# A change to a kernel

A Trainium2 kernel in Tile. Each change is traced through the code before it is run; then its result is given, and at the end why.

## The inputs

From the reference program:

~~~python
D_MODEL = 2048
BATCH = 1
SEQ = 256
DEPTH = 2
N_A_LAYERS = DEPTH // 2
N_B_LAYERS = DEPTH - N_A_LAYERS
EPS = 1e-6
GLA_HEADS = 4
GLA_KEY_DIM = D_MODEL // 2
GLA_VAL_DIM = D_MODEL
GLA_HEAD_K = GLA_KEY_DIM // GLA_HEADS
GLA_HEAD_V = GLA_VAL_DIM // GLA_HEADS
GLA_GATE_RANK = 16
GLA_GATE_NORMALIZER = 16.0
GLA_CHUNK = 64
MOBA_HEADS = 16
MOBA_HEAD_DIM = D_MODEL // MOBA_HEADS
MOBA_BLOCK = 256
MOBA_TOPK = 3
MOBA_Q_CHUNK = 32
REL_BUCKETS = 32
REL_MAX_DISTANCE = 128
FFN_HIDDEN = ((8 * D_MODEL // 3 + 255) // 256) * 256
CONV_WIDTH = 3
kernel_name = "yoco_gla_moba_convffn_t5bias"
_drawn_inputs = setup_inputs
def setup_inputs(seed: int = 0) -> dict:
    key = jax.random.key(seed)
    ks = jax.random.split(key, 21)
    f32 = jnp.float32
    def nrm(k, shape, scale):
        return jax.random.normal(k, shape, f32) * scale
    def gain(k, shape):
        return 1.0 + 0.02 * jax.random.normal(k, shape, f32)
    D, KD, VD, R = D_MODEL, GLA_KEY_DIM, GLA_VAL_DIM, GLA_GATE_RANK
    HD = MOBA_HEADS * MOBA_HEAD_DIM
    F = FFN_HIDDEN
    return {
        "x": nrm(ks[0], (BATCH, SEQ, D), 1.0),
        "gla_norm": gain(ks[1], (N_A_LAYERS, D)),
        "gla_w_in": nrm(ks[2], (N_A_LAYERS, D, 2 * KD + 2 * VD), D ** -0.5),
        "gla_gk_w1": nrm(ks[3], (N_A_LAYERS, D, R), D ** -0.5),
        "gla_gk_w2": nrm(ks[4], (N_A_LAYERS, R, KD), R ** -0.5),
        "gla_gk_b": nrm(ks[5], (N_A_LAYERS, KD), 0.1),
        "gla_o_norm": gain(ks[6], (N_A_LAYERS, GLA_HEAD_V)),
        "gla_w_out": nrm(ks[7], (N_A_LAYERS, VD, D), VD ** -0.5),
        "kv_norm": gain(ks[8], (D,)),
        "kv_w": nrm(ks[9], (D, 2 * HD), D ** -0.5),
        "k_norm_w": gain(ks[10], (MOBA_HEAD_DIM,)),
        "moba_norm": gain(ks[11], (N_B_LAYERS, D)),
        "moba_w_q": nrm(ks[12], (N_B_LAYERS, D, HD), D ** -0.5),
        "moba_q_norm": gain(ks[13], (N_B_LAYERS, MOBA_HEAD_DIM)),
        "moba_w_out": nrm(ks[14], (N_B_LAYERS, HD, D), HD ** -0.5),
        "rel_bias": nrm(ks[15], (REL_BUCKETS, MOBA_HEADS), 0.2),
        "ffn_norm": gain(ks[16], (DEPTH, D)),
        "ffn_w_up": nrm(ks[17], (DEPTH, D, 2 * F), D ** -0.5),
        "ffn_conv_w": nrm(ks[18], (DEPTH, CONV_WIDTH, 2 * F), CONV_WIDTH ** -0.5),
        "ffn_conv_b": nrm(ks[19], (DEPTH, 2 * F), 0.02),
        "ffn_w_down": nrm(ks[20], (DEPTH, F, D), F ** -0.5),
    }
def setup_inputs(seed=0):
    import zlib
    import numpy as np
    out = dict(_drawn_inputs(seed))
    spreads = {}
    factors = {'gla_o_norm': 4.389,
     'kv_norm': 8.0,
     'k_norm_w': 8.0,
     'moba_norm': 8.0,
     'moba_q_norm': 8.0,
     'ffn_norm': 3.051,
     'ffn_conv_b': 3.02,
     'rel_bias': 3.101}
    for name, (base, spread) in spreads.items():
        noise = np.random.default_rng([zlib.crc32(name.encode()), seed]).standard_normal(out[name].shape)
        drawn = base * np.exp(spread * noise) if base else spread * noise
        out[name] = __import__('jax').numpy.asarray(drawn.astype(out[name].dtype))
    for name, factor in factors.items():
        out[name] = (out[name] * factor).astype(out[name].dtype)
    return out
~~~

## The kernel

This version passes the check below. Parts that the changes do not touch are left out, as marked.

~~~python
import math
from contextlib import ExitStack, nullcontext
import concourse.bass as bass
import concourse.tile as tile
from concourse import mybir
from concourse._compat import with_exitstack
F32 = mybir.dt.float32
F32R = mybir.dt.float32r
I32 = mybir.dt.int32
AF = mybir.ActivationFunctionType
OP = mybir.AluOpType
AX = mybir.AxisListType
PSUM = bass.MemoryType.PSUM
DRAM = bass.MemoryType.DRAM
D = 2048
S = 256
KT = D // 128
NP = KT // 2
KD = 1024
VD = 2048
GH = 4
HV = VD // GH
MH = 16
F = 5632
FT = F // 128
EPS = 1e-6
NEG = -3.0e38
C_GN, C_KVN, C_MN, C_FN, C_ON, C_KN, C_QN, C_CW = 0, 16, 32, 48, 80, 84, 85, 86
C_CB = C_CW + 2 * 3 * 2 * FT
NC_COLS = C_CB + 2 * 2 * FT
def _order(text):
    words = text.replace("|", " ").split()
    return [(int(k.rstrip("+")), k.endswith("+")) for k in words], len(text.split("|")[1].split())
EARLY = (1, 3, 5, 7, 9, 11, 13)
ORDERS = {
    "go": [_order("0 1+ 2 3+ 4 | 5 6 7"), _order("0 2 1+ 3+ 4 | 5 6 7")],
    "dn0": [_order("0 2 4 6 8 1+ 10 3+ 12 5+ 14 7+ 16 9+ 17 11+ 13+ 18 15+ | 19 20 21"),
            _order("0 2 4 1+ 6 3+ 8 5+ 10 7+ 12 9+ 14 11+ 13+ 16 15+ 18 17+ 19 | 20 21")],
    "mo": [_order("0 2 1+ 3+ 4 | 5 6 7"), _order("0 2 1+ 3+ 4 | 5 6 7")],
    "dn1": [_order("0 2 4 6 8 1+ 10 3+ 12 5+ 14 7+ 16 9+ 17 11+ 13+ 18 15+ | 19 20 21"),
            _order("0 1+ 2 3+ 4 5+ 6 7+ 8 9+ 10 11+ 12 13+ 14 15+ 16 17+ 18+ | 19 20 21")],
    "k": [_order("0 1+ 2 3+ 4+ | 5 6 7")],
    "mq": [_order("0 1 2+ 3 4 | 5 6 7")],
    "up": [_order("0 1 2 3+ 4 5+ | 6 7")] + [_order("0 1 2 3+ 4 | 5 6 7")] * 4,
    "g": [_order("0 2 5 1+ 3+ 4+ | 6 7")],
}
DIRECT = ("k", "mq", "g", "up")
BLOCKS = (0, 4, 8, 12, 16)
GROUPS = [j for j in range(FT // 2) if j not in BLOCKS and j - 1 not in BLOCKS]
TURNS = ((0, (1, 2)), (0, (1, 2)), (1, (0, 1)), (1, (0, 1)), (1, (1, 2)), (1, (1, 2)))
class WeightStream:
    AHEAD = 2
    def __init__(self, tc, raw, parts):
        self.tc, self.nc, self.raw, self.parts = tc, tc.nc, raw, parts
        self.chunks, self.halves = [], []
        self.tiles, self.split = {}, {}
        self.n_dma = self.n_split = 0
        self.cuts, self.lead, self.deep, self.free = {}, {}, set(), set()
        self.sums, self.slot, self.first = {}, None, []
        self.latest = []
    def add(self, w, g, cols):
        for c0 in range(0, cols, 2048):
            n = min(2048, cols - c0)
            for o in range(0, n, 1024):
                self.halves.append((len(self.chunks), o, "plain"))
            self.chunks.append((w, g, c0, n))
    def add_quads(self, w, g, order, deep, free):
        first = len(self.halves)
        for i, (_, seven) in enumerate(order[0]):
            c = len(self.chunks)
            self.halves += ([(c, 0, "b11"), (c, 1024, "wide"), (c, 0, "t13"), (c, 0, "t24")] if seven else
                            [(c, 0, "wide"), (c, 1024, "wide")])
            self.chunks.append((w, g, 2048 * i, 2048))
        if deep:
            self.deep.update(range(first, len(self.halves)))
        if free:
            self.free.update(range(first, len(self.halves)))
    def _dma(self, upto):
        while self.n_dma < min(upto, len(self.chunks)):
            w, g, c0, n = self.chunks[self.n_dma]
            t = self.raw.tile([128, 2048], F32, name="wraw")
            for a, b in self.cuts.get(self.n_dma, ((0, n),)):
                rows = w[g, 128 * c0:128 * (c0 + n)].rearrange("(p c) -> p c", p=128)
                self.nc.sync.dma_start(t[:, a:b], rows[:, a:b])
                for job in self.lead.get((self.n_dma, a), ()):
                    job()
            self.tiles[self.n_dma] = t
            self.n_dma += 1
    def _sums(self, c):
        V, src = self.nc.vector, self.tiles[c]
        t13, t24 = (self.slot([128, 1024], F32, k) for k in ("t13", "t24"))
        V.tensor_sub(t13, src[:, 512:1536], src[:, 0:1024])
        V.tensor_add(t24[:, :512], t13[:, 512:], src[:, :512])
        V.tensor_sub(t24[:, 512:], src[:, 1536:], t24[:, :512])
        self.sums[c] = {"t13": t13, "t24": t24}
    def behind(self):
        stack = ExitStack()
        for ins in self.latest:
            stack.enter_context(self.tc.issue_after(ins))
        return stack
    def in_order(self, n, engine):
        return self.tc.issue_after(self.latest[engine]) if n not in self.free and self.latest else nullcontext()
    def prefetch(self, i):
        nc = self.nc
        while self.n_split < len(self.halves):
# ... lines 106 to 109 left out
            self._dma(c + 1)
            for c_, _, kind_ in self.halves[n:n + (5 if n in self.deep else 3)]:
                if kind_ == "b11" and c_ not in self.sums:
                    self._dma(c_ + 1)
                    self._sums(c_)
            src = self.sums[c][kind] if kind in ("t13", "t24") else self.tiles[c][:, o:o + 1024]
            if kind == "b11":
                src = src[:, :512]
            if kind != "plain" and n % 4 == 3 or n in self.deep and n % 2:
                hi, lo = self.slot([128, 1024], F32R, "whi"), self.slot([128, 1024], F32R, "wlo")
            else:
                hi = self.parts.tile([128, 1024], F32R, name="whi")
                lo = self.parts.tile([128, 1024], F32R, name="wlo")
            for a, b in ((0, 512), (512, 1024)) if n < 2 else ((0, src.shape[1]),):
                with self.tc.issue_after(self.first[min(n, 1)]) if n + a else nullcontext():
                    with self.in_order(n, 0):
                        one = nc.scalar.copy(hi[:, a:b], src[:, a:b])
                with self.in_order(n, 1):
                    two = nc.vector.tensor_sub(lo[:, a:b], src[:, a:b], hi[:, a:b].bitcast(F32))
                self.latest = [one.ins, two.ins]
            self.split[n] = (hi, lo)
            self.n_split += 1
            if kind == "t24":
                del self.sums[c]
            if kind == "wide" and o == 1024 or kind == "plain" and (
                    self.n_split == len(self.halves) or self.halves[self.n_split][0] != c):
                del self.tiles[c]
                self._dma(c + 4)
    def get(self, i):
        self.prefetch(i)
        return self.split.pop(i)
@with_exitstack
def trunk(ctx: ExitStack, tc: tile.TileContext, xT, x0g, x_tok, cst, msk, w1p, w2a, w_k, w_qa, w_v2, w_v, w_gs, w_g, w_go,
# ... lines 143 to 145 left out
    V, A, T = nc.vector, nc.scalar, nc.tensor
    keep = ctx.enter_context(tc.tile_pool(name="keep", bufs=1))
    big = ctx.enter_context(tc.tile_pool(name="big", bufs=38))
    raw = ctx.enter_context(tc.tile_pool(name="raw", bufs=3))
    parts = ctx.enter_context(tc.tile_pool(name="parts", bufs=3))
    tmp = ctx.enter_context(tc.tile_pool(name="tmp", bufs=7))
    small = ctx.enter_context(tc.tile_pool(name="small", bufs=2))
    banks = ctx.enter_context(tc.tile_pool(name="banks", bufs=8, space=PSUM))
    dram = ctx.enter_context(tc.tile_pool(name="dram", bufs=1, space=DRAM))
    def slot(shape, dt, name):
        return big.tile(shape, dt, name=name, tag="slot")
    def temp(name, shape=(128, 2, S), dt=F32):
        return tmp.tile(list(shape), dt, name=name, tag="temp")
    def bank(name, shape):
        return banks.tile(list(shape), F32, name=name, tag="bank")
    def accs():
        return [bank(f"acc{t}", (128, 512)) for t in range(2)]
    ws = WeightStream(tc, raw, parts)
    plan = [(w_v2, 1, 16384), (w_v, 2, 8192), (w_k, "k", None), (w_qa, 2, 8192), (w_gs, "g", None), (w_g, 2, 8192), (w_go, "go", None),
            (w_up0s, w_up0, "up"), (w_dn0, "dn0", None),
            (w_mq, (0,), 8192), (w_mqs, "mq", None), (w_mq, (1,), 8192), (w_kk, 4, 8192), (w_kv, 4, 8192), (w_mo, "mo", None),
            (w_up1s, w_up1, "up"), (w_dn1, "dn1", None)]
    for w, groups, cols in plan:
        if cols == "up":
            for J in range(FT // 2):
                if J in BLOCKS:
                    ws.add_quads(w, BLOCKS.index(J), ORDERS["up"][BLOCKS.index(J)], False, False)
                elif J in GROUPS:
                    ws.add(groups, GROUPS.index(J), 8192)
            continue
        if cols is None:
            for g, order in enumerate(ORDERS[groups]):
                ws.add_quads(w, g, order, groups in ("go", "mo"), groups == "mo")
            continue
        for g in range(groups) if isinstance(groups, int) else groups:
            ws.add(w, g, cols)
    ws.slot = slot
    hs = [slot([128, 2, 2, S], F32, f"h{p}") for p in range(NP // 2)]
    h = [hs[p // 2][:, p % 2] for p in range(NP)]
    cs = keep.tile([128, NC_COLS], F32, name="cs")
    mk = keep.tile([128, 256], F32, name="mk")
    ones = keep.tile([128, 128], F32R, name="ones")
    kqw = keep.tile([128, 1], F32, name="kqw")
    mhalf = keep.tile([128, 8], F32, name="mhalf")
# ... lines 190 to 199 left out
    def load_x(p, i=slice(0, 2), queue=nc.sync):
        return queue.dma_start(h[p][:, i], xT[p].rearrange("a (b c) -> a b c", b=2)[:, i])
    begun = A.dma_start(h0[:, 0], x0g)
    with tc.issue_after(begun.ins):
        begun = load_x(0, 1, A)
    with tc.issue_after(begun.ins):
        A.preload_act_table_set("natural_log_exp_and_others")
        load_x(1, queue=A)
    ws.cuts = {0: ((0, 512), (512, 1024), (1024, 2048)), 1: ((0, 1024), (1024, 2048))}
    ws.lead[2, 0] = [lambda: nc.sync.dma_start(cs[:, :C_CW], cst[:, :C_CW])]
    for p, at in ((2, (1, 1024)), (3, (2, 0)), (4, (3, 0)), (5, (4, 0)), (6, (5, 0)), (7, (6, 0))):
        ws.lead.setdefault(at, []).append(lambda p=p: load_x(p))
    w1f = slot([128, KT, 16], F32, "w1f")
    w2s = slot([17, KD], F32, "w2s")
    def load_rest():
        nc.sync.dma_start(w1f.rearrange("a b c -> a (b c)"), w1p)
        nc.sync.dma_start(w2s, w2a)
        nc.sync.dma_start(cs[:, C_CW:], cst[:, C_CW:])
        nc.sync.dma_start(mk, msk)
    def load_rows(c):
        xt.append(slot([128, 2, 512], F32, "xt"))
        nc.sync.dma_start(xt[c], x_tok[:, :, 512 * c:512 * c + 512].rearrange("t p f -> p t f"))
    xt = []
    for c in range(4):
        ws.lead.setdefault((5 + c, 0), []).append(lambda c=c: load_rows(c))
    ws.lead[9, 0] = [load_rest]
    ws._dma(3)
    ident = mk[:, 0:128]
    tri = mk[:, 128:256].bitcast(I32)
    def col(c):
        return gn[:, c - C_GN:c - C_GN + 1] if C_GN <= c < C_GN + KT else cs[:, c:c + 1]
    def make_xw(p, c, name, src):
        x = slot([128, 2, 2 * S], F32R, name)
        for i in range(2):
            n = col(c + 2 * p + i)
            if not ws.first:
                hi = V.tensor_scalar(x[:, i, :S], src[:, i, :], n, None, op0=OP.mult)
            else:
                hi = A.activation(x[:, i, :S], src[:, i, :], AF.Copy, scale=n)
            ws.first.append(hi.ins)
            V.scalar_tensor_tensor(x[:, i, S:], src[:, i, :], n, x[:, i, :S].bitcast(F32),
                                   op0=OP.mult, op1=OP.subtract)
        return x
    def spread_sum(ps, sq):
        halves_ = temp("sum_parts", dt=F32R)
        split(halves_[:, 0], halves_[:, 1], sq)
        for i in range(2):
            T.matmul(ps, ones, halves_[:, i], start=i == 0, stop=i == 1)
    cur = [0]
    later = []
    def after(steps, job):
        later.append((cur[0] + steps, job))
    def step():
        due = [job for at, job in later if at <= cur[0]]
        later[:] = [(at, job) for at, job in later if at > cur[0]]
        for job in due:
            job()
        halves_ = ws.get(cur[0])
        cur[0] += 1
        return halves_
    def gemm_tok(xs, groups=1, evacuate=lambda ps: ps):
        out_ = [accs() for _ in range(groups)]
        for q0 in range(0, KT, 2):
            for ps in out_:
                hi, lo = step()
                for ks in ((0,), (1,)) if cur[0] < 3 and groups > 1 else ((0, 1),):
                    tiles_ = [(q0 + k, t, k * 512) for k in ks for t in range(2)]
                    for x0 in (0, S):
                        for kt, t, c in tiles_:
                            T.matmul(ps[t], xs(kt)[:, x0 + 128 * t:x0 + 128 * t + 128], hi[:, c:c + 512],
                                     start=kt == 0 and x0 == 0, stop=False)
                    for kt, t, c in tiles_:
                        T.matmul(ps[t], xs(kt)[:, 128 * t:128 * t + 128], lo[:, c:c + 512],
                                 start=False, stop=kt == KT - 1)
        got = out_ if groups > 1 else evacuate(out_[0])
        ws.prefetch(cur[0])
        return got
    def behind(job):
        with ws.behind():
            job()
    def combine(k, halves_, into, wait=0):
        (a0, a1), (b0, b1) = halves_
        t = temp("comb", (128, 4, 128))
        V.tensor_add(t[:, 0], a1, b1)
        V.tensor_sub(t[:, 1], t[:, 0], a0)
        V.tensor_sub(t[:, 2], a0, a1)
        V.tensor_sub(t[:, 3], b0, t[:, 1])
        def rounded():
            c = slot([128, 4, 2, 128], F32R, "comb")
            split(c[:, :, 0], c[:, :, 1], t)
            into[k] = c
        if wait:
            after(wait, lambda: behind(rounded))
        else:
            rounded()
    def combine_parts(k, xs, into, wait=0):
        t = temp("whole")
        V.tensor_add(t, xs[k][:, :, :S], xs[k][:, :, S:])
        combine(k, [(t[:, i, :128], t[:, i, 128:]) for i in range(2)], into, wait)
    def combine_late(k, xs, into):
        behind(lambda: combine_parts(k, xs, into, 2))
    def sevens(name):
        return {k for order, _ in ORDERS[name] for k, seven in order if seven}
    def down(name, xs, combos, res, done, jobs, only=None):
        for b, (order, n_tail) in enumerate(ORDERS[name]):
            if only not in (None, b):
                continue
            loaded = (name, b) != ("dn1", 1)
            new = [k for k, seven in order if seven and k not in combos]
            todo = {i: list(js) for i, js in jobs.get(b, {}).items()}
            for k in new:
                at = next(i for i, (k_, _) in enumerate(order) if k_ == k)
                back, make = {"dn": (4, combine_late), "up": (2, combine_late)}.get(name[:2], (2, combine_parts))
                todo.setdefault(max(at - back, 0), []).append(lambda k=k, make=make: make(k, xs, combos))
            p = {}
            left = dict.fromkeys(range(1, 9), 0)
# ... lines 316 to 319 left out
            def prods(*todo, apart=()):
                w = step()
                for n, _, _ in todo:
                    if n not in p:
                        p[n] = bank(f"p{n}", (128, 512))
                turns = [(xi, wi, job) for xi, wi in ((0, 0), (1, 0), (0, 1)) for job in todo]
                if apart:
                    turns.sort(key=lambda turn: apart.index(turn[2][0]))
                for xi, wi, (n, x, f) in turns:
                    left[n] -= 1
                    T.matmul(p[n], x[xi], w[wi][:, 512 * f:512 * f + 512], start=n not in begun, stop=left[n] == 0)
                    begun.add(n)
            def part(k, i, t):
                x = xs[k][:, i, 128 * t:]
                return x[:, :128], x[:, S:S + 128]
            def comb(k, f):
                return combos[k][:, f, 0], combos[k][:, f, 1]
# ... lines 337 to 396 left out
    def rows(xs):
        return lambda kt: xs[kt // 2][:, kt % 2, :]
    def split(dst_hi, dst_lo, src):
        A.copy(dst_hi, src)
        V.tensor_sub(dst_lo, src, dst_hi.bitcast(F32))
    class Norm:
        def __init__(self, c, name, woven=False):
            self.c, self.name, self.is_woven, self.xs = c, name, woven, []
            self.ss = small.tile([128, 2, 4], F32, name="ss_n")
        def operand(self, p, src):
            self.xs.append(make_xw(p, self.c, self.name, src))
        def square(self, t, c, src):
            A.activation(temp("junk", (128, 512)), src, AF.Square, accum_out=self.ss[:, t, c:c + 1])
        def close(self):
            m = small.tile([128, 2], F32, name="m_n")
            self.col = small.tile([128, 2], F32, name="col_n")
            V.tensor_reduce(m, self.ss, axis=AX.X, op=OP.add)
            V.tensor_scalar(m, m, 1.0 / D, EPS, op0=OP.mult, op1=OP.add)
            nc.gpsimd.tensor_tensor(self.col, m, mhalf[:, :2], op=OP.pow)
        def weave(self):
            self.woven = small.tile([128, 2], F32, name="woven_n")
            for t in range(2):
                for i in range(4):
                    q = 2 * (i % 2) + t
                    A.copy(self.woven[32 * i:32 * i + 32, t:t + 1], self.col[32 * q:32 * q + 32, i // 2:i // 2 + 1])
        def spread(self, to):
            d = temp("diag", (128, 2, 128))
            for t in range(2):
                V.tensor_scalar(d[:, t], ident, self.col[:, t:t + 1], None, op0=OP.mult)
            ps = bank("row", (128, S))
            spread_sum(ps, d.rearrange("p a b -> p (a b)"))
            A.copy(to, ps[:to.shape[0]])
# ... lines 429 to 442 left out
    vg = [[slot([128, 2, 512], F32R, f"vg{hd}") for t in range(2)] for hd in range(GH)]
    def split_rows(v, src, scale):
        A.activation(v[:, 0, :], src, AF.Copy, scale=scale)
        V.scalar_tensor_tensor(v[:, 1, :], src, scale, v[:, 0, :].bitcast(F32), op0=OP.mult, op1=OP.subtract)
    def v_out(v, ps, n):
        r0, r1 = (n.col[:, t:t + 1] for t in range(2))
        split_rows(v[0], ps[0], r0)
        A.activation(v[1], ps[1], AF.Copy, scale=r1)
    def mix(out_, v, n, ph, pl, p1):
        vh, vl = v[0][:, 0, n:n + 128], v[0][:, 1, n:n + 128]
        T.matmul(out_, vh, ph, start=True, stop=False)
        T.matmul(out_, vh, pl, start=False, stop=False)
        T.matmul(out_, vl, ph, start=False, stop=False)
        T.matmul(out_[:, 128:], v[1][:, n:n + 128], p1, start=False, stop=True)
    def turned(name, groups, a=4, t=2):
        scratch_ = dram.tile([groups, 4, 32, 4, a * t * 32], F32, name=name)
        def fresh():
            return slot([128, 4, a, t, 32], F32, "z")
        def square(z, src, t):
            V.transpose(z[:, :, :, t].rearrange("p q a c -> p a q c"), src.rearrange("p (a q c) -> p a q c", q=4, c=32))
        def store(g, z):
            nc.gpsimd.dma_start(scratch_[g].rearrange("i r q x -> (i r) (q x)"),
                                z.rearrange("p q a t c -> p (q a t c)"))
        def load(g):
            f = slot([128, 4, a * t * 32], F32, "turned")
            for q in range(4):
                nc.gpsimd.dma_start(f[32 * q:32 * q + 32], scratch_[g][:, :, q].rearrange("i r x -> r i x"))
            return f.rearrange("p i (a t c) -> p a t i c", a=a, t=t)
        def through(g, z, jobs, fetch=2):
            got = {}
            after(1, lambda: store(g, z))
            after(fetch, lambda: got.update(f=load(g)))
            def run(job):
                with ws.behind():
                    job(got["f"])
            for lag, job in jobs:
                after(lag, lambda job=job: run(job))
        return fresh, square, through
    w1s = [slot([128, 8, 128], F32R, f"w1s{i}") for i in range(2)]
# ... lines 482 to 492 left out
    def gate_rank():
        zps = bank("z", (128, 512))
        for kt in range(KT):
            T.matmul(zps, w1s[kt // 8][:, kt % 8, :], xs(kt), start=kt == 0, stop=kt == KT - 1)
        zt, zl = temp("zt", (16, S)), temp("zl", (16, S))
        A.copy(zt, zps[:16, S:])
        A.copy(zl, zps[32:48, :S])
# ... lines 500 to 505 left out
    def gate_logits(hd):
        gp = bank("gk", (128, 2, S))
        for i in range(2):
            T.matmul(gp[:, i, :], w2t[:, (2 * hd + i) * 128:(2 * hd + i + 1) * 128], zst,
                     start=True, stop=True)
        gp = gp.rearrange("p a b -> p (a b)")
        A.activation(la[hd // 2][:, hd % 2], gp, AF.Abs)
        A.activation(ng[hd // 2][:, hd % 2], gp, AF.Relu, scale=-1.0 / 16.0)
    def gate_decay():
        for i in range(2):
            A.activation(la[i], la[i], AF.Exp, scale=-1.0)
        for i in range(2):
            A.activation(la[i], la[i], AF.Ln, bias=1.0)
            V.scalar_tensor_tensor(la[i], la[i], -1.0 / 16.0, ng[i], op0=OP.mult, op1=OP.subtract)
        for hd in range(GH):
            V.tensor_tensor_scan(bt[hd // 2][:, hd % 2], smask, la[hd // 2][:, hd % 2], 0.0, OP.mult, OP.add)
    def gate_split():
        for i in range(2):
            split(w1s[i][:, :, :16], w1s[i][:, :, 32:48], w1f[:, 8 * i:8 * i + 8, :])
        A.copy(w2t[0:17], w2s)
        A.copy(w2t[64:81], w2s)
        V.tensor_sub(w2t[32:49], w2s, w2t[0:17].bitcast(F32))
    def v_gla(hd, ps):
        for t in range(2):
            split_rows(vg[hd][t], ps[t], nrm.col[:, t:t + 1])
    after(18, gate_split)
    after(21, gate_rank)
# ... lines 533 to 539 left out
        after(0, lambda hd=hd, ps=ps: v_gla(hd, ps))
    def chunks(t):
        return t.rearrange("p a (c j) -> p a c j", j=64)
    def tiles(t):
        return t.rearrange("p a (c j) -> p a c j", j=128)
    kie, qq, dec = [], [], []
    def blocks(t):
        return t.rearrange("p (t i c) -> p t i c", t=2, i=4)
    def ordered(name, f, scale):
        w = temp(name)
        for i in range(2):
            A.activation(blocks(w[:, i]), f[:, i], AF.Copy, scale=scale[i] if isinstance(scale, list) else scale)
        return w
    def chunks(t):
        return t.rearrange("p a (c j) -> p a c j", j=64)
    def tiles(t):
        return t.rearrange("p a (c j) -> p a c j", j=128)
    kie, qq, dec = [], [], []
    def keys(hd, f):
        k = ordered("k", f, 1.0)
        b = bcum[hd]
        d = small.tile([128, 2, 4], F32, name="dec", bufs=4)
        last = chunks(b)[:, :, :, 63:64]
        A.activation(d[:, :, :, None], last, AF.Exp)
        ke = slot([128, 2, 2, 2, 128], F32, "kie")
        qk = slot([128, 2, 2 * S], F32, "qq")
        eb = temp("eb")
        A.activation(eb, b, AF.Exp, scale=-1.0)
        V.tensor_mul(ke[:, :, :, 0, :], tiles(k), tiles(eb))
        A.copy(ke[:, :, :, 1, 64:], ke[:, :, :, 0, 64:])
        db = temp("db")
        V.tensor_sub(chunks(db), last.to_broadcast([128, 2, 4, 64]), chunks(b))
        A.activation(db, db, AF.Exp)
        V.tensor_mul(ke[:, :, :, 1, :64], tiles(k)[:, :, :, :64], tiles(db)[:, :, :, :64])
        V.tensor_mul(qk[:, :, 384:448], ke[:, :, 0, 1, :64], d[:, :, 1:2].to_broadcast([128, 2, 64]))
        V.tensor_mul(qk[:, :, 448:512], k[:, :, 64:128], db[:, :, 64:128])
        kie.append(ke)
        qq.append(qk)
        dec.append(d)
    def queries(hd, f):
        q = ordered("q", f, 1.0)
        eb = temp("eb")
        A.activation(eb, bcum[hd], AF.Exp)
        qk = qq[hd]
        V.tensor_mul(qk[:, :, :S], q, eb)
        A.copy(qk[:, :, 256:320], qk[:, :, 128:192])
        V.tensor_mul(qk[:, :, 320:384], qk[:, :, 192:256], dec[hd][:, :, 2:3].to_broadcast([128, 2, 64]))
    def evacuated(ps, scale):
        z = fresh()
        for t in range(2):
            tok = temp("tok", (128, 512))
            A.activation(tok, ps[t], AF.Copy, scale=scale[:, t:t + 1])
            square(z, tok, t)
        return z
    fresh, square, through = turned("keys", 2)
    zs = {}
    def key_rows(t, g, x):
        if t == 0:
            zs[g] = fresh()
        A.activation(x, x, AF.Copy, scale=nrm.col[:, t:t + 1])
        square(zs[g], x, t)
        if t:
            through(g, zs[g], [(8 + i, lambda f, hd=2 * g + i, i=i: keys(hd, f[:, 2 * i:2 * i + 2]))
                               for i in range(2)])
    x_sums = {}
    down("k", nrm.xs, x_sums, None, key_rows, {})
    att = slot([128, 2, 512], F32, "att")
    nc.gpsimd.memset(att, 0.0)
    heads = [{} for _ in range(GH)]
    def gla_scores(hd):
# ... lines 610 to 621 left out
        ar = slot([128, 2, 384], F32R, "attr")
        split(ar[:, 0], ar[:, 1], at[:, 0:384])
        heads[hd]["p"] = ar
    def gla_values(hd):
        p, v = heads[hd].pop("p"), vg[hd]
        o = slot([128, 2, 512], F32, "o")
        ss = small.tile([128, 2], F32, name="ss_o", bufs=4)
        for t, parts_ in enumerate((((0, 0),), ((1, 0), (2, 1)))):
# ... lines 630 to 633 left out
            A.copy(o[:, t, :], op)
            A.activation(temp("junk", (128, 512)), op, AF.Square, accum_out=ss[:, t:t + 1])
        r = small.tile([128, 2], F32, name="r_o", bufs=4)
        V.tensor_scalar(r, ss, 1.0 / HV, EPS, op0=OP.mult, op1=OP.add)
        nc.gpsimd.tensor_tensor(r, r, mhalf[:, :2], op=OP.pow)
        heads[hd]["o"], heads[hd]["r"] = o, r
    col16 = small.tile([128, 2], F32, name="col16", bufs=1)
    V.tensor_scalar(col16, nrm.col, 1.0 / 16.0, None, op0=OP.mult)
    fresh, square, through = turned("queries", 2)
    for g in range(2):
        z = gemm_tok(xs, 1, lambda ps: evacuated(ps, col16))
        jobs = []
        for i in range(2):
            hd = 2 * g + i
            jobs += [(8 + i, lambda f, hd=hd, i=i: queries(hd, f[:, 2 * i:2 * i + 2]))]
            after((10, 22)[g] + i, lambda hd=hd: gla_scores(hd))
            after((12, 24)[g] + i, lambda hd=hd: gla_values(hd))
        through(g, z, jobs)
    go, go_sums = [], {}
    def gated(c, f):
        g = ordered("g", f[:, 2 * (c % 2):], [col(C_ON + 2 * (c % 2) + i) for i in range(2)])
        gx = slot([128, 2, 2 * S], F32R, "go")
        split(gx[:, :, :S], gx[:, :, S:], g)
        if c in sevens("go"):
            combine(c, [(g[:, i, :128], g[:, i, 128:]) for i in range(2)], go_sums)
        go.append(gx)
    def gate(hd, ps):
        z = fresh()
        for t in range(2):
            g = temp("tok", (128, 512))
            A.activation(g, ps[t], AF.Silu, scale=nrm.col[:, t:t + 1])
            V.scalar_tensor_tensor(g, heads[hd]["o"][:, t, :], heads[hd]["r"][:, t:t + 1], g,
                                   op0=OP.mult, op1=OP.mult)
            square(z, g, t)
        return z
    fresh, square, through = turned("gates", GH)
    zg = {}
    def gate_rows(t, hd, g):
        if t == 0:
            zg[hd] = fresh()
        A.activation(g, g, AF.Silu, scale=nrm.col[:, t:t + 1])
        V.scalar_tensor_tensor(g, heads[hd]["o"][:, t, :], heads[hd]["r"][:, t:t + 1], g, op0=OP.mult, op1=OP.mult)
        square(zg[hd], g, t)
        if t:
            through(hd, zg[hd], [(8 + hd + 2 * i, lambda f, c=2 * hd + i: gated(c, f)) for i in range(2)])
    down("g", nrm.xs, x_sums, None, gate_rows, {})
    for hd in (2, 3):
        z = gemm_tok(xs, 1, lambda ps: gate(hd, ps))
        through(hd, z, [(8 + hd + i, lambda f, c=2 * hd + i: gated(c, f)) for i in range(2)])
    def lag_of(J):
        if J + 1 in BLOCKS:
            order, n_tail = ORDERS["up"][BLOCKS.index(J + 1)]
            pairs = sum(seven for _, seven in order)
            return 2 * len(order) + 2 * pairs if pairs > 1 else 2 * (len(order) - n_tail) + 2 * pairs + 2
        if J - 1 in BLOCKS:
            return 13
        return 9 if J < FT // 2 - 2 else 8
    def ffn(layer, nrm, then):
        xs = rows(nrm.xs)
        hid, sums = [], {}
        whole = [None, None]
        cw = C_CW + layer * 3 * 2 * FT
        cb = C_CB + layer * 2 * FT
        turned = dram.tile([FT // 2, 16, 32, 4, 64], F32, name=f"turned{layer}")
        def square(ps):
            z = slot([128, 16, 2, 32], F32, "z")
            for t in range(2):
                tok = temp("tok", (128, 512))
                A.activation(tok, ps[t], AF.Copy, scale=nrm.woven[:, t:t + 1])
                V.transpose(z[:, :, t, :], tok.rearrange("p (a b) -> p a b", b=32))
            return z
        def store(J, z):
            nc.gpsimd.dma_start(turned[J].rearrange("(a i) r q c -> (i r) a (q c)", a=4),
                              z.rearrange("p (a q) t c -> p a (q t c)", a=4))
        def load(J):
            f = slot([128, 4, S], F32, "upT")
            for q in range(4):
                nc.gpsimd.dma_start(f[32 * q:32 * q + 32].rearrange("p a (i c) -> p (a i) c", i=4),
                                  turned[J][:, :, q, :].rearrange("a r c -> r a c"))
            return f
        def convolve(j, t):
            au = temp("au")
            with ws.behind():
                for i in range(2):
                    n = i * FT + j
                    A.activation(au[:, i, :], t[:, i, :], AF.Identity, bias=col(cb + n),
                                 scale=col(cw + 2 * 2 * FT + n))
            for i in range(2):
                n = i * FT + j
                V.scalar_tensor_tensor(au[:, i, 1:], t[:, i, :S - 1], col(cw + 2 * FT + n), au[:, i, 1:],
                                       op0=OP.mult, op1=OP.add)
                V.scalar_tensor_tensor(au[:, i, 2:], t[:, i, :S - 2], col(cw + n), au[:, i, 2:],
                                       op0=OP.mult, op1=OP.add)
            A.activation(au[:, 0, :], au[:, 0, :], AF.Silu)
            V.tensor_mul(au[:, 0, :], au[:, 0, :], au[:, 1, :])
            if j % 2 == 0:
                hid.append(slot([128, 2, 2 * S], F32R, "hid"))
            split(hid[-1][:, j % 2, :S], hid[-1][:, j % 2, S:], au[:, 0, :])
            whole[j % 2] = (au[:, 0, :128], au[:, 0, 128:])
            if j % 2 and j // 2 in EARLY:
                combine(j // 2, whole, sums)
        f, first = {}, {}
        def onto(J, z):
            lag = lag_of(J)
            after(1, lambda: store(J, z))
            after(lag - 7, lambda: f.update({J: load(J)}))
            for i in range(2):
                after(lag + 2 * i, lambda i=i: convolve(2 * J + i, f[J][:, 2 * i:2 * i + 2, :]))
        def up_rows(t, J, x):
            if t == 0:
                first[J] = slot([128, 16, 2, 32], F32, "z")
            A.activation(x, x, AF.Copy, scale=nrm.woven[:, t:t + 1])
            V.transpose(first[J][:, :, t, :], x.rearrange("p (a b) -> p a b", b=32))
            if t:
                onto(J, first[J])
        x_sums = {}
        for J in range(FT // 2):
            if J in BLOCKS:
                b = BLOCKS.index(J)
                down("up", nrm.xs, x_sums, None, lambda t, c, x: up_rows(t, J + c - 2 * b, x), {}, b)
            elif J in GROUPS:
                onto(J, gemm_tok(xs, 1, square))
        then(hid, sums)
    def scratch(name):
        t = dram.tile([2, 128, D], F32, name=name)
        return lambda a, c: t[a, :, 512 * c:512 * c + 512]
    def onward(nrm, keep_row, parked=None):
        sums = {}
        def done(t, c, x):
            sums[t, c] = x
            nc.gpsimd.dma_start(keep_row(t, c), x)
            nrm.square(t, c, x)
        def back(q):
            tp = bank("hf", (128, 2, S))
            for i in range(2):
                for t in range(2):
                    f = 128 * (q % 2 * 2 + i)
                    to = tp[:, i, 128 * t:128 * t + 128]
                    if nrm.is_woven:
                        to = tp[:, i, :].rearrange("p (t i c) -> p i t c", t=2, i=4)[:, 2 * t:2 * t + 2]
                    T.transpose(to, sums[t, q // 2][:, f:f + 128], ident)
            nrm.operand(q, tp)
            if parked is not None:
                x = temp("hf")
                A.copy(x, tp)
                nc.gpsimd.dma_start(parked[q], x.rearrange("a b c -> a (b c)"))
        return done, back
    def middle(name, xs, combos, res, nrm, keep_row, at, feature_major, parked=None):
        done, back = onward(nrm, keep_row, parked)
        jobs = {}
        for q, (b, i) in enumerate(at):
            jobs.setdefault(b, {}).setdefault(i, []).append(lambda q=q: back(q))
        down(name, xs, combos, res, done, jobs)
        for q in range(len(at), NP):
            after(1 if feature_major else q - 3, lambda q=q: back(q))
        after(2 if feature_major else 3, nrm.close)
        if feature_major:
            after(3, nrm.weave)
    rows1, rows2, rows3 = scratch("rows1"), scratch("rows2"), scratch("rows3")
    hspill = dram.tile([NP, 128, 2 * S], F32, name="hspill")
    def from_input(t, c):
        return x_tok[t, :, 512 * c:512 * c + 512]
    def last_down(hid, sums):
        def done(t, c, x):
            (A if t and c % 2 else nc.sync).dma_start(out[t, :, 512 * c:512 * c + 512], x)
        down("dn1", hid, sums, rows3, done, {})
    n_ffn = Norm(C_FN, "xw", True)
    middle("go", go, go_sums, from_input, n_ffn, rows1, TURNS, True)
    n_q = Norm(C_MN, "xw")
    ffn(0, n_ffn, lambda hid, sums: middle("dn0", hid, sums, rows1, n_q, rows2,
                                            ((1, 1), (1, 2), (1, 2), (1, 2)), False, hspill))
    V.scalar_tensor_tensor(kqw, col(C_KN), 128.0 ** -0.5, col(C_QN), op0=OP.mult, op1=OP.mult)
    bias, bias_from = [], []
    bscr = dram.tile([MH, 384], F32, name="bscr")
    def bias_inputs():
        oh = slot([32, 384], F32, "oh")
        rl = small.tile([32, MH], F32, name="rl", bufs=1)
        nc.gpsimd.dma_start(oh, onehot)
        nc.gpsimd.dma_start(rl, rel)
        bias_from.extend((oh, rl))
    def bias_rows():
        oh, rl = bias_from
        bp = bank("biasrow", (MH, 384))
        T.matmul(bp, rl, oh, start=True, stop=True)
        brow = temp("brow", (MH, 384))
        A.copy(brow, bp)
        V.memset(brow[:, 0:127], NEG)
        nc.gpsimd.dma_start(bscr, brow)
    def bias_load(g):
        t = slot([128, 4, S], F32, "bias")
        s = bscr[:]
        nc.gpsimd.dma_start(t, bass.AP(tensor=s.tensor, offset=s.offset + 4 * g * 384,
                                       ap=[[1, 128], [384, 4], [1, S]]))
        bias.append(t)
    head_z, head_square, head_through = turned("heads", 8)
    def head_rows(t_, sq, t, src):
        r = n_q.col[:, t:t + 1]
        A.activation(sq[:, t, :], src, AF.Square, scale=r)
        A.activation(t_[:, t, :], src, AF.Copy, scale=r)
    def head_norm(ps, name):
        t_, sq = slot([128, 2, 512], F32, name), slot([128, 2, 512], F32, "hsq")
        for t in range(2):
            head_rows(t_, sq, t, ps[t])
        return head_scaled(t_, sq)
    def head_scaled(t_, sq):
        ss = small.tile([128, 8], F32, name="ss")
        V.tensor_reduce(ss, sq.rearrange("p t (h d) -> p (t h) d", d=128), axis=AX.X, op=OP.add)
        V.tensor_scalar(ss, ss, 1.0 / 128, EPS, op0=OP.mult, op1=OP.add)
        rr = small.tile([128, 8], F32, name="rr")
        nc.gpsimd.tensor_tensor(rr, ss, mhalf, op=OP.pow)
        u = t_.rearrange("p t (h d) -> p (t h) d", d=128)
        V.tensor_mul(u, u, rr[:, :, None].to_broadcast([128, 8, 128]))
        z = head_z()
        for t in range(2):
            head_square(z, t_[:, t], t)
        return z
    def features(x, f, scale, t0):
        A.activation(f[0].rearrange("p a (i c) -> p a i c", i=4), x[:, :, 0], AF.Copy, scale=scale)
        for c in range(2):
            w = temp("feat", (128, 2, S - 128 * t0))
            for i in range(2):
                A.activation(w[:, i].rearrange("p (t i c) -> p t i c", i=4, c=32), x[:, 2 * c + i, t0:], AF.Copy,
                             scale=scale)
            split(f[1][c][:, :, 0, :], f[1][c][:, :, 1, :], w)
    qf, kf, ox, ox_sums = [], [], [], {}
    pts, p0s, p1s = [], [], []
    prob_z, prob_square, prob_through = turned("probs", MH // 2, 3)
    def softmax(hd):
# ... lines 862 to 865 left out
        for i, (a, b) in enumerate(((0, 0), (0, 1), (1, 0))):
            T.matmul(sp[:, 128:384], q1[:, a, :], k1[:, b, :], start=i == 0, stop=i == 2)
        s = temp("s", (128, 384))
        st = small.tile([128, 4], F32, name="st")
        bt = bias[hd // 4][:, hd % 4, :]
        for t, (c0, c1) in enumerate(((0, 128), (128, 384))):
            n = c1 - c0
            rev = bass.AP(tensor=bt.tensor, offset=bt.offset + n - 1, ap=[bt.ap[0], [-1, n]])
            V.tensor_tensor_reduce(s[:, c0:c1], sp[:, c0:c1], rev, -1.0, 3.0e38, OP.add, OP.min,
                                   st[:, t:t + 1])
            A.activation(s[:, c0:c1], s[:, c0:c1], AF.Exp, bias=st[:, t:t + 1], scale=-1.0,
                         accum_out=st[:, 2 + t:3 + t])
        V.reciprocal(st[:, 2:4], st[:, 2:4])
        for t, (c0, c1) in enumerate(((0, 128), (128, 384))):
            V.tensor_scalar(s[:, c0:c1], s[:, c0:c1], st[:, 2 + t:3 + t], None, op0=OP.mult)
        if hd % 2 == 0:
            pts.append(prob_z())
        prob_square(pts[-1], s, hd % 2)
        if hd % 2:
# ... lines 885 to 887 left out
    def spread_weights(hd, f):
        if hd % 8 == 0:
            p1s.append(slot([128, 8, 128], F32, "p1"))
        if hd % 2 == 0:
            p0s.append(slot([128, 2, 2, S], F32R, "p0"))
        hi, lo = (p0s[-1][:, hd % 2, i].rearrange("p (a i c) -> p a i c", a=2, i=4) for i in range(2))
        split(hi, lo, f[:, :2])
        A.copy(p1s[-1][:, hd % 8].rearrange("p (i c) -> p i c", i=4), f[:, 2])
    def values(v, p):
# ... lines 897 to 901 left out
        o = slot([128, 2, 2 * S], F32R, "ox")
        split(o[:, :, :S], o[:, :, S:], op)
        if p in sevens("mo"):
            w = slot([128, 2, S], F32, "ow")
            A.copy(w, op)
            def sums():
                with ws.behind():
                    combine(p, [(w[:, i, :128], w[:, i, 128:]) for i in range(2)], ox_sums)
            after(2, sums)
        ox.append(o)
    xkv = []
    values_at = [cur[0] + 66 + 8 + 3]
# ... lines 914 to 918 left out
    def fetch(m):
        hf.append(slot([128, 2, 2, S], F32, "hf"))
        for q in (0, 1):
            nc.gpsimd.dma_start(hf[m][:, q], hspill[2 * m + q].rearrange("a (b c) -> a b c", b=2))
    for m in range(NP // 2):
        after(18 + m, lambda m=m: fetch(m))
    for p in range(NP):
        after(26 + p, lambda p=p: xkv.append(make_xw(p, C_KVN, "xkv", hf[p // 2][:, p % 2])))
    xs = rows(n_q.xs)
    q8, rows_of = [], {}
    def q_features(g, z):
        if g % 2 == 0:
            q8.append(slot([128, 8, 128], F32, "q0"))
        q1 = slot([128, 4, 2, 128], F32R, "q1")
        f = (q8[-1][:, g % 2 * 4:g % 2 * 4 + 4], (q1[:, 0:2], q1[:, 2:4]))
        qf.append(f)
        head_through(g, z, [(11, lambda x: features(x, f, 1.0, 1))])
    def q_rows(t, c, x):
        if t == 0:
            rows_of[c] = slot([128, 2, 512], F32, "q"), slot([128, 2, 512], F32, "hsq")
        head_rows(*rows_of[c], t, x)
        if t:
            q_features(1 + c, head_scaled(*rows_of[c]))
    q_features(0, gemm_tok(xs, 1, lambda ps: head_norm(ps, "q")))
    down("mq", n_q.xs, {}, None, q_rows, {})
    q_features(3, gemm_tok(xs, 1, lambda ps: head_norm(ps, "q")))
    xs = rows(xkv)
    for g in range(4):
# ... lines 947 to 949 left out
        f = (k8[:, g % 2 * 4:g % 2 * 4 + 4], [slot([128, 2, 2, S], F32R, f"k1{c}") for c in range(2)])
        kf.append(f)
        head_through(4 + g, z, [(10, lambda x, f=f: features(x, f, kqw, 0))])
        for i in range(4):
# ... lines 954 to 964 left out
def _chunks(w):
    import numpy as np
    g, _, n = w.shape
    full = n // 2048 * 2048
    body = w[:, :, :full].reshape(g, 128, full // 2048, 2048).transpose(0, 2, 1, 3).reshape(g, -1)
    return np.ascontiguousarray(np.concatenate([body, w[:, :, full:].reshape(g, -1)], axis=1))
def _groups(w, width):
    k, n = w.shape
    return _chunks(w.reshape(k // 128, 128, n // width, width).transpose(2, 1, 0, 3)
                   .reshape(n // width, 128, -1))
def _both_groups(w):
    k, _ = w.shape
    return _chunks(w.reshape(k // 256, 2, 128, 2, 512).transpose(2, 0, 3, 1, 4).reshape(1, 128, -1))
def _quads(w, orders):
    import numpy as np
    k, n = w.shape
    q = w.reshape(k // 256, 2, 128, n // 1024, 2, 512).transpose(3, 2, 0, 1, 4, 5)
    q = np.stack([q[..., 0, 0, :], q[..., 0, 1, :], q[..., 1, 1, :], q[..., 1, 0, :]], axis=3)
    rows_ = []
    for g, (order, n_tail) in enumerate(orders):
        body, tail = (q[g][:, [k for k, _ in part]] for part in (order[:-n_tail], order[-n_tail:]))
        tail = tail[:, :, [0, 3, 1, 2]].reshape(128, n_tail, 2, 2, 512).transpose(0, 2, 1, 3, 4)
        rows_.append(np.concatenate([body.reshape(128, -1), tail.reshape(128, -1)], axis=1))
    return _chunks(np.stack(rows_))
def _pairs(w):
    k, n = w.shape
    return w.reshape(k, 2, n // 256, 128).transpose(0, 2, 1, 3).reshape(k, n)
def _columns(w, starts, width):
    import numpy as np
    w = _pairs(w)
    return np.concatenate([w[:, 512 * j:512 * j + width] for j in starts], axis=1)
def _buckets():
    import numpy as np
    d = np.arange(256)
    big = 16 + (np.log(np.maximum(d, 1).astype(np.float32) / np.float32(16))
                / np.float32(math.log(8.0)) * np.float32(16)).astype(np.int32)
    b = np.where(d < 16, d, np.minimum(big, 31))
    oh = np.zeros((32, 384), np.float32)
    oh[b, 127 + d] = 1.0
    return oh
def kernel(**inputs):
# ... lines 1006 to 1009 left out
    def cols(v):
        return np.ascontiguousarray(v.reshape(-1, 128).T)
    def slab(t):
        return np.ascontiguousarray(t.reshape(NP, 2, 128, S).transpose(0, 2, 1, 3)).reshape(NP, 128, 2 * S)
# ... lines 1014 to 1052 left out
    args = [nc.dram_tensor(n, v.shape, mybir.dt.from_np(v.dtype), kind="ExternalInput").ap()
            for n, v in arrays.items()]
    args.append(nc.dram_tensor("out_0_dram", (2, 128, D), F32, kind="ExternalOutput").ap())
# ... lines 1056 to 1061 left out
~~~

## The check

Each version is built for the chip and then run in the instruction-level simulator with its race detector on. The run must end, and the outputs must be finite and agree with the reference within bounds. A version can fail by a data race, a semaphore race, a deadlock, NaN or inf, wrong values, a read of memory that it has not written, or a refusal by the build. The simulator fills memory that was never written with NaN and refuses most reads of bytes that still belong to an earlier tile. Tile gives a tile its slot at its first write; tiles of one tag take their slots in the order in which the code first writes them, while other ready work may be reordered; a deadlock over slots is found when the kernel is built.

## Change 1, to the kernel above

~~~diff
--- before.py
+++ after.py
@@ -41,7 +41,7 @@
             _order("0 1+ 2 3+ 4 5+ 6 7+ 8 9+ 10 11+ 12 13+ 14 15+ 16 17+ 18+ | 19 20 21")],
     "k": [_order("0 1+ 2 3+ 4+ | 5 6 7")],
     "mq": [_order("0 1 2+ 3 4 | 5 6 7")],
-    "up": [_order("0 1 2 3+ 4 5+ | 6 7")] + [_order("0 1 2 3+ 4 | 5 6 7")] * 4,
+    "up": [_order("0 1 2 3+ 4 5+ | 6 7")] * 5,
     "g": [_order("0 2 5 1+ 3+ 4+ | 6 7")],
 }
 DIRECT = ("k", "mq", "g", "up")
@@ -687,11 +687,10 @@
             return 2 * len(order) + 2 * pairs if pairs > 1 else 2 * (len(order) - n_tail) + 2 * pairs + 2
         if J - 1 in BLOCKS:
             return 13
-        return 9 if J < FT // 2 - 2 else 8
+        return 9 if J < FT // 2 - 2 else 7
     def ffn(layer, nrm, then):
         xs = rows(nrm.xs)
         hid, sums = [], {}
-        whole = [None, None]
         cw = C_CW + layer * 3 * 2 * FT
         cb = C_CB + layer * 2 * FT
         turned = dram.tile([FT // 2, 16, 32, 4, 64], F32, name=f"turned{layer}")
@@ -711,34 +710,38 @@
                 nc.gpsimd.dma_start(f[32 * q:32 * q + 32].rearrange("p a (i c) -> p (a i) c", i=4),
                                   turned[J][:, :, q, :].rearrange("a r c -> r a c"))
             return f
-        def convolve(j, t):
-            au = temp("au")
-            with ws.behind():
-                for i in range(2):
-                    n = i * FT + j
-                    A.activation(au[:, i, :], t[:, i, :], AF.Identity, bias=col(cb + n),
-                                 scale=col(cw + 2 * 2 * FT + n))
+        def taps(j, t, au):
             for i in range(2):
                 n = i * FT + j
-                V.scalar_tensor_tensor(au[:, i, 1:], t[:, i, :S - 1], col(cw + 2 * FT + n), au[:, i, 1:],
+                A.activation(au[i][:, j % 2, :], t[:, i, :], AF.Identity, bias=col(cb + n),
+                             scale=col(cw + 2 * 2 * FT + n))
+            for i in range(2):
+                n = i * FT + j
+                u = au[i][:, j % 2]
+                V.scalar_tensor_tensor(u[:, 1:], t[:, i, :S - 1], col(cw + 2 * FT + n), u[:, 1:],
                                        op0=OP.mult, op1=OP.add)
-                V.scalar_tensor_tensor(au[:, i, 2:], t[:, i, :S - 2], col(cw + n), au[:, i, 2:],
+                V.scalar_tensor_tensor(u[:, 2:], t[:, i, :S - 2], col(cw + n), u[:, 2:],
                                        op0=OP.mult, op1=OP.add)
-            A.activation(au[:, 0, :], au[:, 0, :], AF.Silu)
-            V.tensor_mul(au[:, 0, :], au[:, 0, :], au[:, 1, :])
-            if j % 2 == 0:
-                hid.append(slot([128, 2, 2 * S], F32R, "hid"))
-            split(hid[-1][:, j % 2, :S], hid[-1][:, j % 2, S:], au[:, 0, :])
-            whole[j % 2] = (au[:, 0, :128], au[:, 0, 128:])
-            if j % 2 and j // 2 in EARLY:
-                combine(j // 2, whole, sums)
+        def product(au):
+            A.activation(au[0], au[0], AF.Silu)
+            V.tensor_mul(au[0], au[0], au[1])
+        def hidden(J, au):
+            hid.append(slot([128, 2, 2 * S], F32R, "hid"))
+            split(hid[-1][:, :, :S], hid[-1][:, :, S:], au[0])
+            if J in EARLY:
+                combine(J, [(au[0][:, i, :128], au[0][:, i, 128:]) for i in range(2)], sums, 1)
+        def convolve(J, t):
+            au = temp("gate"), temp("value")
+            behind(lambda: taps(2 * J, t[:, 0:2, :], au))
+            after(2, lambda: behind(lambda: taps(2 * J + 1, t[:, 2:4, :], au)))
+            after(3, lambda: behind(lambda: product(au)))
+            after(4, lambda: behind(lambda: hidden(J, au)))
         f, first = {}, {}
         def onto(J, z):
             lag = lag_of(J)
             after(1, lambda: store(J, z))
             after(lag - 7, lambda: f.update({J: load(J)}))
-            for i in range(2):
-                after(lag + 2 * i, lambda i=i: convolve(2 * J + i, f[J][:, 2 * i:2 * i + 2, :]))
+            after(lag, lambda: convolve(J, f[J]))
         def up_rows(t, J, x):
             if t == 0:
                 first[J] = slot([128, 16, 2, 32], F32, "z")
~~~

### Trace

1. The diff in order.
   - `ORDERS["up"]`: all five entries become `0 1 2 3+ 4 5+ | 6 7`. This touches the up blocks at J = 4, 8, 12, 16, `x_sums`, and the tag "slot".
   - `lag_of`: the last value goes from 8 to 7, for J = 20 and 21.
   - `whole` is removed.
   - `convolve` becomes `taps`, `product` and `hidden`, working on two `temp` tiles (`gate`, `value`) per J, spread over steps 0, 2, 3 and 4. The tag is "temp" (7 slots).
   - `combine` in `hidden` now gets `wait=1`.
   - `onto` makes one `convolve(J, f[J])` job where there were two. Its `store` and `load` lines are kept. The memory is the DRAM tile `turned{layer}`.

2. Block length after the first hunk. The order has 8 entries, two of them sevens. `add_quads` gives 6·2 + 2·4 = 20 halves, so 20 steps where the old blocks 1 to 4 had 18. `lag_of(3)`: J + 1 = 4 is in `BLOCKS`, pairs = 2, so the lag is 2·8 + 2·2 = 20. J = 7, 11 and 15 get the same value. The load is due 13 steps after `onto`, and the store 1 step after. The weight rows come from `_quads(w, orders)`, which reads an order per block; the `kernel` lines that call it are left out. The stream reads the same `ORDERS` table.

3. Are the combos for k = 5 written before the later blocks read them? `new = [k for k, seven in order if seven and k not in combos]` with one shared `x_sums` per layer. Block 0 already has 3+ and 5+, so it fills both keys; blocks 1 to 4 find them present. The effect is that `x_sums[5]` now stays live up to block 16, one more 4 KiB tile of tag "slot".

4. Does that tile overfill the 38 slots? During block 16, with e the end of J = 15, `hid` holds J = 0 to 14 (15 tiles), the early combos hold 7, `xw` 8 and `x_sums` 2, so 32. `upT` of J = 15 adds 1. `t13` and `t24` add 2, and the `whi`/`wlo` slot pairs 2 or 4. The sum is 37 to 39 if all coincide. The sums die with the split of `t24`, and the tail 6, 7 has no sevens, so the two `z` tiles of J = 16 and 17 come after that. Parts of `down` and `prefetch` are left out, so this total cannot be closed exactly. It remains a possible slot cycle, not an established one.

5. Order of `hid`. Each `hidden(J)` appends once, at lag + 4.
   - J = 3: end + 24. J = 4: its `onto` falls about 20 steps after that end, plus 9 + 4. In order.
   - J = 4 and 5, from one block, with T the step of `onto` for J = 5: T + 11 and T + 17. `hidden(4)` runs before `convolve(5)`, which is due at T + 13. Only `hidden` appends, so the list stays ordered.
   - J = 6: `onto` at about T + 8, appended at about T + 21.
   - J = 19, 20, 21, with e the end of J = 21: e − 3, e + 3, e + 11. Ordered.

   `dn0` wants 19, 20 and 21 in its tail, far past step 11.

6. Operands of the new code. `au[i][:, j % 2, :]` is [128, 256] SBUF fp32. `taps(2 * J, t[:, 0:2, :], au)` reads t[:, i], with bias and scale taken from `cs` columns; the second call takes t[:, 2:4]. Row j % 2 of both tiles is written by the Identity activation before the two multiply-adds. `product` at step 3 follows both `taps` calls (steps 0 and 2), so all of `au[0]` and `au[1]` is written. `split(hid[-1][:, :, :S], hid[-1][:, :, S:], au[0])` has shapes [128, 2, 256] on all sides. All legal.

7. Temps. `gate` lives steps 0 to 4, or 5 with nothing further, since `combine` reads it at step 4. `value` lives 0 to 3. With J = 6 starting at T + 17, gate 5, gate 6 and value 6 are live, plus `comb`, so 4 of 7 slots. A `tok` or two fit beside them. `comb` with `wait=1` is read one step later by `rounded`. That closes for the printed users of the tag.

8. The changed lag of 7, as used inside `onto`: `after(1, lambda: store(J, z))`, then `after(lag - 7, lambda: f.update({J: load(J)}))`. For J = 20: 21 is not in `BLOCKS`, 19 is not, and 20 < 20 is false, so lag = 7 and the load is `after(0, ...)`. Does the load still come behind the store? Let cur = C when `onto` runs. `later` gets (C + 1, store) and (C, load). The next `step()` takes `due = [job for at, job in later if at <= cur[0]]` with cur = C: only the load. The store is called one step later, at C + 1.

9. The same with the old value: lag 8 gave both entries C + 1, and list order put the store first. With lag 9 (J = 2, 6, 18, 19) the load is at C + 2; with lag 13, C + 6; with lag 20, C + 13. Only J = 20 and 21 invert, in both layers. For J = 21, `then` enters `down`, whose first `step()` calls the load in the same way.

10. Does anything else write `turned[20]` earlier? The tile is `dram.tile([FT // 2, 16, 32, 4, 64], F32, name=f"turned{layer}")`, new per layer, and `store(J, z)` writes only `turned[J]`. When `load(20)` is traced, slices 0 to 19 have writers and slice 20 has none. Tile derives its dependencies from accesses traced so far, so the load gets no wait on the later store; the store is instead ordered behind the load as a write after a read. That rules out a race between the two and makes the stale read certain.

11. What follows. `load(20)` issues four GpSimd DMAs that read unwritten DRAM, which the simulator fills with NaN, into `upT`. `taps` for J = 20 would carry it on to `hid` and the outputs. The Trainium skill's page on DMA engines says a DMA reading what an earlier one wrote must wait on that one's completion; here the writer is not even earlier in the program.

12. Weighing. The slot count of step 4 is possible only, and would be met at the build as a deadlock. The load ahead of its store is certain on every schedule, first met in layer 0 at J = 20. The first fault should be a read of DRAM that nothing has written, with NaN as its consequence should the read itself go unreported. The forecast is G, with E as the near alternative.

Verdict before the run: it reads memory that it has not written, or goes out of bounds (chance of passing: 3 in 100).

### Result

The version produced NaN or inf.

~~~text
NonfiniteError: turned0_3286 has 32768 nan elements, 100%
~~~

## Trying a fix

Steps 8 to 10 found this. The message's `turned0` is layer 0's DRAM tile; 32768 = 16·32·64 is one of `load`'s four reads, wholly NaN. A repair must trace `store` first; flooring the load's delay at 1 keeps the new lag of 7.

~~~diff
--- before.py
+++ after.py
@@ -741,5 +741,5 @@
             lag = lag_of(J)
             after(1, lambda: store(J, z))
-            after(lag - 7, lambda: f.update({J: load(J)}))
+            after(max(lag - 7, 1), lambda: f.update({J: load(J)}))
             after(lag, lambda: convolve(J, f[J]))
         def up_rows(t, J, x):
~~~

For J = 20 and 21 both entries fall at C + 1, and list order traces `store` before `load`, so the DMAs get a dependency. `convolve` still comes six steps after the load. The failing version got past the build, so the slots closed there; the load's later place barely alters their order. A value or slot fault hidden behind the NaN is possible, but the operands and the order of `hid` hold in the printed code. Chance of passing: 87 in 100.

The patched version passed the check.

The run confirms that tracing `store` ahead of `load` removes the NaN, and the whole version passes; it was not run on a chip. The patch cures the fault and adds no needless order. The lag of 7 stays; `load` and `convolve` are six steps apart for J = 20 and 21. Both jobs now fall due together, so their order rests on the `store` line standing first. No second printed place needs mending.

## Why change 1 failed

The rule is that a read through DRAM must be traced after the write it needs, since dependencies come from accesses already traced. It comes from the code, and both runs bear it out. Before the change, lag 8 made the two jobs due in the same step, and only their order in `later` protected them. A chip would be harmed: the load would take whatever that DRAM held, and wrong numbers would follow (not run).

The trace in hindsight. Steps 8 and 10 decided it and hold. The verdict's class, a read of unwritten memory, was not the one reported: the result is NaN, step 12's near alternative.

Step 9 is short: "With lag 9 (J = 2, 6, 18, 19)" should be J = 0, 2, 4, 6, 8, 10, 12, 14, 16, 18 and 19, eleven values.

Step 4's slot total, 37 to 39 of 38, rested on left-out lines. The failing run got past the build, and the patched version keeps the same orders and tiles and passes, so no slot cycle arises. That pass also bears out that step 7's temps fit and that step 5's order of `hid` holds.

To carry over. When a lag constant in a deferred-job schedule is lowered, put the smallest value into every delay derived from it, and check that each load through DRAM still comes after its store, including ties settled by list order.
